# A change to a kernel

A Trainium2 kernel in raw Bass. Each change is traced through the code before it is run; then its result is given, and at the end why.

## The inputs

From the reference program:

~~~python
D_MODEL = 1024
BATCH = 1
SEQ = 1024
DEPTH = 1
GRID_W = 64
HEAD_DIM = 64
D_MIX = D_MODEL
A_HEADS = 8
A_KV_HEADS = 2
B_HEADS = 8
A_WIDTH = A_HEADS * HEAD_DIM
A_KV_WIDTH = A_KV_HEADS * HEAD_DIM
B_WIDTH = B_HEADS * HEAD_DIM
SPLITS = (A_WIDTH, A_KV_WIDTH, A_KV_WIDTH, A_WIDTH, B_WIDTH, B_WIDTH, B_WIDTH, B_WIDTH)
D_IN = sum(SPLITS)
Q_BLOCK = 128
AXIS_DIM = HEAD_DIM // 2
ROPE_PAIRS = AXIS_DIM // 2
ROPE_THETA = 10000.0
NA_KH = 8
NA_KW = 16
NA_COL_BLOCK = 16
NA_BAND = NA_COL_BLOCK + NA_KW
EPS = 1e-6
D_DN = 512
DN_HEADS = 4
DN_HEAD_DIM = 128
CONV_WIDTH = 4
CHUNK = 64
D_ATT = 512
ATT_HEADS = 8
ATT_HEAD_DIM = 64
DILATED_PATTERNS = ((128, 1), (512, 4), (2048, 16))
N_BUCKETS = 32
MAX_DISTANCE = 2048
D_MIX_2 = D_DN + D_ATT
D_IN_2 = 4 * D_DN + 2 * DN_HEADS + 4 * D_ATT
_drawn_inputs = setup_inputs
def setup_inputs(seed=0):
    out = dict(first_inputs(seed))
    for name, value in second_inputs(seed + 1).items():
        if name != "x":
            out[name + "_2"] = value
    return out
def setup_inputs(seed=0):
    import zlib
    import numpy as np
    out = dict(_drawn_inputs(seed))
    spreads = {}
    factors = {'norm_gain': 8.0,
     'q_norm_a': 8.0,
     'k_norm_a': 8.0,
     'na_rpb': 8.0,
     'q_norm_w_2': 8.0,
     'k_norm_w_2': 8.0,
     'rel_bias_2': 3.013}
    for name, (base, spread) in spreads.items():
        noise = np.random.default_rng([zlib.crc32(name.encode()), seed]).standard_normal(out[name].shape)
        drawn = base * np.exp(spread * noise) if base else spread * noise
        out[name] = __import__('jax').numpy.asarray(drawn.astype(out[name].dtype))
    for name, factor in factors.items():
        out[name] = (out[name] * factor).astype(out[name].dtype)
    return out
~~~

## The kernel

This version passes the check below. Parts that the changes do not touch are left out, as marked.

~~~python
from contextlib import ExitStack
import numpy as np
import concourse.bass as bass
from concourse import mybir
F32 = mybir.dt.float32
F32R = mybir.dt.float32r
ACT = mybir.ActivationFunctionType
ALU = mybir.AluOpType
AX = mybir.AxisListType
P = 128
SEQ = 1024
NT = SEQ // P
D = 1024
KT = D // P
HD = 64
EPS = 1e-6
NEG = -1.0e30
A_HEADS, A_KV, B_HEADS = 8, 2, 8
GROUP = A_HEADS // A_KV
D_IN = 3328
QA0, KA0, VA0, GA0, QB0, KB0, VB0, GB0 = 0, 512, 640, 768, 1280, 1792, 2304, 2816
GRID_W, ROWS = 64, 16
NA_KH, NA_KW = 8, 16
RIDX = 2 * NA_KH - 1
CIDX = 2 * NA_KW - 1
NA_LINE = 2 * GRID_W
# ... lines 27 to 30 left out
ATT_HEADS = 8
# ... lines 32 to 35 left out
class Kit:
    def __init__(self, nc, ctx, clears=True, side="left"):
        self.nc, self.ctx, self.owned, self.side = nc, ctx, [], side
        if clears:
            ctx.callback(self.retire)
    def retire(self):
        if self.owned:
            self.nc.clear_and_free_semaphores(self.owned)
            self.nc.all_engine_barrier()
    def sb(self, name, shape, dt=F32):
        return self.ctx.enter_context(self.nc.sbuf_tensor(name, shape, dt, side=self.side))
    def psum(self, name, shape=(P, 8, 512)):
        return self.ctx.enter_context(self.nc.psum_tensor(name, list(shape), F32))
    def sem(self, name):
        self.owned.append(self.nc.alloc_semaphore(name))
        return self.owned[-1]
    def sems(self, name, n):
        return [self.sem(f"{name}{i}") for i in range(n)]
def rows(ap, t, c0=0, c1=None):
    return ap[t * P:(t + 1) * P, c0:c1 if c1 is not None else ap.shape[1]]
class Part:
    def __init__(self, sync, gpsimd, tensor, scalar, vector, s, weights=None):
        self.weights = weights
        self.sync, self.gpsimd, self.tensor, self.scalar, self.vector, self.s = sync, gpsimd, tensor, scalar, vector, s
class Turner:
    def __init__(self, nc, k, tag, h, ident, hT_hi, hT_lo, ps, banks, h_ready):
        self.nc, self.ident, self.ps, self.banks = nc, ident, ps, banks
        self.hT_hi, self.hT_lo, self.h_of, self.h_ready = hT_hi, hT_lo, h, h_ready
        self.half_transposed = k.sem(tag + "half_transposed")
        self.hi_ready = k.sem(tag + "hi_ready")
        self.lo_ready = k.sem(tag + "lo_ready")
    def turn(self, pe, t):
        pe.wait_ge(self.h_ready, t + 1)
        for half in range(2):
# ... lines 70 to 79 left out
        for half in range(2):
# ... lines 81 to 84 left out
        for half in range(2):
# ... lines 86 to 90 left out
class Norm(Turner):
    def __init__(self, nc, k, tag, x_dram, gain_dram, ident, hT_hi, hT_lo, ps, x_ring, h_ring, gain):
        super().__init__(nc, k, tag, lambda t: h_ring[t % 2], ident, hT_hi, hT_lo, ps, (6, 7), k.sem(tag + "h_ready"))
        self.x_dram, self.gain_dram = x_dram, gain_dram
        self.x, self.h, self.gain = x_ring, h_ring, gain
        self.stat = k.sb(tag + "stat", [P, 4, NT])
        self.x_loaded = k.sems(tag + "x_loaded", len(x_ring))
        self.gain_loaded = k.sem(tag + "gain_loaded")
        self.squares_summed = k.sem(tag + "squares_summed")
        self.var_ready = k.sem(tag + "var_ready")
        self.std_ready = k.sem(tag + "std_ready")
        self.rstd_ready = k.sem(tag + "rstd_ready")
# ... lines 103 to 134 left out
class Chunk:
    def __init__(self, col0, width, by, chan=False, dst=None, spill=None, at=0, silu=False, scale=None,
                 before=None, more=0, more_dst=None):
        self.col0, self.width, self.by, self.chan, self.dst = col0, width, by, chan, dst
        self.spill, self.at, self.silu, self.scale = spill, at, silu, scale
        self.before = before
        self.more, self.more_dst = more, more_dst
        self.total = width + more
        self.jobs = 2 * (width // P) if chan else NT
class Projection:
    RING = 3
    LAG = 3
    def __init__(self, nc, k, tag, w_dram, chunks, hT_hi, hT_lo, ps, norm, more=0, banks=(0, 1, 2, 3, 4, 5)):
        self.norm, self.banks = norm, banks
        self.nc, self.w_dram, self.chunks, self.hi, self.lo, self.ps = nc, w_dram, chunks, hT_hi, hT_lo, ps
        self.raw = k.sb(tag + "w_raw", [P, KT, CW + more])
        self.w_hi = k.sb(tag + "w_hi", [P, 2, KT, CW + more], F32R)
        self.gains = k.sb(tag + "gains", [P, 2, HD]) if more else None
        self.w_lo = k.sb(tag + "w_lo", [P, 2, KT, CW + more], F32R)
# ... lines 154 to 159 left out
        self.job_done = k.sem(tag + "job_done")
        self.emptied = {"act": k.sem(tag + "emptied_by_act"), "dve": k.sem(tag + "emptied_by_dve")}
        self.stored = k.sems(tag + "stored", self.RING)
        self.jobs = []
# ... lines 164 to 193 left out
    def sync(self, sp, also=None):
# ... lines 195 to 226 left out
    def gpsimd(self, pool, first=2, end=None):
        for c in range(first, len(self.chunks) if end is None else end):
            self.split_lo(pool, self.nc.gpsimd, c)
    def multiply(self, pe, c, j, between=None):
        ch, n = self.chunks[c], self.number[c, j]
        w_hi, w_lo = self.w_hi[:, c % 2], self.w_lo[:, c % 2]
# ... lines 233 to 261 left out
    def empty(self, eng, by, c, j):
        ch, n = self.chunks[c], self.number[c, j]
        eng.wait_ge(self.job_done, n + 1)
# ... lines 265 to 332 left out
class QueryTurns:
    def __init__(self, nc, g, k, ps, bank):
        self.nc, self.g, self.ps, self.bank = nc, g, ps, bank
        self.units = [(t, h) for t in range(NT) for h in range(A_HEADS)]
        self.hi = k.sb("a_q_hi", [P, 2, 4 * P], F32R)
        self.lo = k.sb("a_q_lo", [P, 2, 4 * P], F32R)
        self.twice = k.sb("a_q_twice", [P, 2, 4, 2, HD])
        self.doubled = k.sem("a_q_doubled")
        self.transposed = k.sem("a_q_transposed")
        self.hi_ready = k.sem("a_q_hi_ready")
        self.lo_ready = k.sem("a_q_lo_ready")
        self.scores_ready = k.sem("a_scores_ready")
    def double(self, pool, grp):
# ... lines 346 to 349 left out
        self.nc.gpsimd.tensor_copy(self.twice[:, grp % 2, :, :, :],
                                   src.unsqueeze(2).to_broadcast([P, 4, 2, HD])).then_inc(self.doubled, 1)
# ... lines 352 to 359 left out
    def high(self, act, grp):
        act.wait_ge(self.transposed, grp + 1)
        if grp >= 2:
            act.wait_ge(self.scores_ready, 4 * (grp - 1))
        self.nc.scalar.copy(self.hi[:, grp % 2, :], self.ps[:, self.bank, :]).then_inc(self.hi_ready, 1)
    def low(self, dve, grp):
        dve.wait_ge(self.hi_ready, grp + 1)
        self.nc.vector.tensor_tensor(self.lo[:, grp % 2, :], self.ps[:, self.bank, :], self.hi[:, grp % 2, :].bitcast(F32),
                                     ALU.subtract).then_inc(self.lo_ready, 1)
def project_1_part(nc, g, k, ps, hT_hi, hT_lo, q_turns):
# ... lines 370 to 383 left out
    pr = Projection(nc, k, "p1_", g.w_in, chunks, hT_hi, hT_lo, ps, norm)
# ... lines 385 to 400 left out
    k_transposed = k.sem("k_transposed")
    kk_ready = k.sem("kk_ready")
    KEYS_AT, QUERIES_AT = 8, 10
    def sync(sp):
# ... lines 405 to 420 left out
        W = 4 * RIDX * NA_LINE
        for i in range(2):
            band = bass.AP(tensor=g.na_lines.tensor, offset=i * GRID_W * W + GRID_W - 1,
                           ap=[[W - 1, GRID_W], [NA_LINE, 4 * RIDX], [1, GRID_W]])
            sp.dma_start(g.na_table[i * GRID_W:(i + 1) * GRID_W, :, :], band).then_inc(na_loaded, 16)
        pr.sync(sp)
    def gpsimd(pool):
        pr.gpsimd(pool, 2, KEYS_AT + 1)
        pool.wait_ge(roped, NT)
        for n in range(2 * A_KV):
            kv, half = n // 2, n % 2
            if n >= 2:
                pool.wait_ge(k_transposed, n - 1)
            src = qkv[:, 4 * half:4 * half + 4, 512 + kv * HD:512 + (kv + 1) * HD]
            nc.gpsimd.tensor_copy(k_twice[:, n % 2, :, :, :],
                                  src.unsqueeze(2).to_broadcast([P, 4, 2, HD])).then_inc(k_doubled, 1)
        pr.gpsimd(pool, KEYS_AT + 1, QUERIES_AT + 1)
        for grp in range(2):
            q_turns.double(pool, grp)
        pr.gpsimd(pool, QUERIES_AT + 1)
    def tensor(pe):
        pe.wait_ge(g.ident_loaded, 32)
        pr.first_tensor(pe)
        for c in range(2, len(chunks)):
# ... lines 445 to 448 left out
            if c == QUERIES_AT:
                pe.wait_ge(kk_ready, 2 * A_KV)
                q_turns.turn(pe, 0)
    def turn_keys(pe, n):
# ... lines 453 to 458 left out
        last.then_inc(k_transposed, 1)
    def scalar(act):
        pr.first_scalar(act)
        for c in range(2, len(chunks)):
            pr.split_hi(act, c + 1)
            pr.empty_chunk(act, "act", c)
            if c == 3:
                act.wait_ge(var_ready, 1)
                nc.scalar.activation(stat[:, 1, :], stat[:, 0, :], ACT.Sqrt).then_inc(std_ready, 1)
    def vector(dve):
# ... lines 469 to 515 left out
        for n in range(2 * A_KV):
            kv, half = n // 2, n % 2
            dve.wait_ge(k_transposed, n + 1)
            both = g.kk[:, kv, half * 512:half * 512 + 512]
            step(nc.vector.tensor_copy(both, ps[:, 6 + n % 2, :]))
            lo = g.kk[HD:P, kv, half * 512:half * 512 + 512]
            nc.vector.tensor_tensor(lo, ps[HD:P, 6 + n % 2, :], lo.bitcast(F32), ALU.subtract).then_inc(kk_ready, 1)
        for c in range(len(chunks)):
            if c == len(chunks) - 1:
                q_turns.low(dve, 0)
            pr.empty_chunk(dve, "dve", c)
# ... lines 527 to 533 stand in the diff
    n_groups = n_units // 4
    q_hi, q_lo = q_turns.hi, q_turns.lo
# ... lines 536 to 543 stand in the diff
    fold_loaded = k.sem("a_fold_loaded")
    v_hi_ready = k.sem("a_v_hi_ready")
    v_lo_ready = k.sem("a_v_lo_ready")
    q_lo_ready, scores_ready = q_turns.lo_ready, q_turns.scores_ready
# ... lines 548 to 551 left out
    pt_lo_ready = k.sem("a_pt_lo_ready")
    values_done = k.sem("a_values_done")
    out_t_ready = k.sem("a_out_t_ready")
    folded = k.sem("a_folded")
    recip_ready = k.sem("a_recip_ready")
    out_stored = k.sem("a_out_stored")
    def sync(sp):
        sp.wait_ge(before.s["k_transposed"], 2 * A_KV)
        sp.dma_start(fold[:, :], g.fold_d).then_inc(fold_loaded, 16)
# ... lines 561 to 568 stand in the diff
            grp, i = u // 4, u % 4
            pe.wait_ge(q_lo_ready, grp + 1)
            if u >= 2:
                pe.wait_ge(prob_ready, u - 1)
            else:
                pe.wait_ge(pr.emptied["dve"], pr.emptied_before(len(pr.jobs) - 2 * (1 - u), "dve"))
            for half in range(2):
                keys = g.kk[:, h // GROUP, half * 512:half * 512 + 512]
                bank = ps[:, 2 * (u % 2) + half, :]
                nc.tensor.matmul(bank, q_hi[:, grp % 2, i * P:(i + 1) * P], keys, start=True, stop=False)
                last = nc.tensor.matmul(bank, q_lo[:, grp % 2, i * P:(i + 1) * P], keys, start=False, stop=True)
            last.then_inc(scores_ready, 1)
        def turn_probs(u):
            pe.wait_ge(prob_ready, u + 1)
            for half in range(2):
                if u >= 1:
                    pe.wait_ge(pt_lo_ready, 2 * u + half - 1)
                for j in range(4):
                    c = 4 * half + j
                    last = nc.tensor.transpose(ps[:, 4 + half, j * P:(j + 1) * P],
                                               prob(u)[:, c // 2, (c % 2) * P:(c % 2) * P + P], g.ident[:, :])
                last.then_inc(half_transposed, 1)
        def values(grp, tiles):
            kv = units[4 * grp][1] // GROUP
            if tiles[0] == 0:
                pe.wait_ge(pt_lo_ready, 8 * (grp + 1))
                pe.wait_ge(v_lo_ready, kv + 1)
                if grp >= 1:
# ... lines 597 to 607 stand in the diff
            pe.wait_ge(out_t_ready, grp + 1)
            if grp == 0:
                pe.wait_ge(fold_loaded, 16)
# ... lines 611 to 616 left out
        q_turns.turn(pe, 1)
# ... lines 618 to 634 left out
    def vector(dve):
        def split_v(kv):
            v0 = 640 + kv * HD
            src = g.qkv_a[:, :, v0:v0 + HD]
            nc.vector.tensor_copy(v[:, kv, :, 0, :], src).then_inc(v_hi_ready, 1)
            dve.wait_ge(v_hi_ready, kv + 1)
            nc.vector.tensor_tensor(v[:, kv, :, 1, :], src, v[:, kv, :, 0, :].bitcast(F32),
                                    ALU.subtract).then_inc(v_lo_ready, 1)
        def row_max(u):
            dve.wait_ge(scores_ready, u + 1)
            s = ps[:, 2 * (u % 2):2 * (u % 2) + 2, :].rearrange("p b n -> p (b n)")
            nc.vector.tensor_reduce(stat[:, 0, u:u + 1], s, AX.X, ALU.max, negate=True).then_inc(max_ready, 1)
        def probs_low(u, half):
            grp, i = u // 4, u % 4
            dve.wait_ge(pt_hi_ready, 2 * u + half + 1)
            nc.vector.tensor_tensor(part(pt_lo, grp, half, i), ps[:, 4 + half, :].rearrange("p (c q) -> p c q", c=4),
                                    part(pt_hi, grp, half, i).bitcast(F32), ALU.subtract).then_inc(pt_lo_ready, 1)
        def copy_out(grp):
            dve.wait_ge(values_done, grp + 1)
# ... lines 654 to 669 left out
        for u in range(n_units + 7):
            grp = u // 4
            if u + 1 < n_units:
                row_max(u + 1)
            if u % 4 == 0 and grp + 1 < n_groups:
                q_turns.low(dve, grp + 1)
# ... lines 676 to 678 left out
                store(grp - 2)
            if u < n_units:
                probs_low(u, 0)
# ... lines 682 to 687 stand in the diff
            if u >= 2:
                act.wait_ge(half_transposed, 2 * (u - 1))
            s = ps[:, 2 * (u % 2):2 * (u % 2) + 2, :].rearrange("p b (c n) -> p (b c) n", c=2)
            nc.scalar.activation(prob(u), s, ACT.Exp, bias=stat[:, 0, u:u + 1],
                                 accum_out=stat[:, 1, u:u + 1]).then_inc(prob_ready, 1)
        def probs_high(u, half):
            grp, i = u // 4, u % 4
            if i == 0 and half == 0 and grp >= 3:
                act.wait_ge(values_done, grp - 2)
            act.wait_ge(half_transposed, 2 * u + half + 1)
            nc.scalar.copy(part(pt_hi, grp, half, i),
                           ps[:, 4 + half, :].rearrange("p (c q) -> p c q", c=4)).then_inc(pt_hi_ready, 1)
        q_turns.high(act, 0)
        exponentials(0)
        q_turns.high(act, 1)
        act.wait_ge(pr.job_done, len(pr.jobs))
        for u in range(n_units):
            probs_high(u, 0)
            probs_high(u, 1)
            if u + 1 < n_units:
# ... lines 708 to 715 stand in the diff
        q_turns = QueryTurns(nc, g, k, ps, 6)
        with ExitStack() as early_ctx:
            early = Kit(nc, early_ctx, clears=False)
            hT_hi = early.sb("hT_hi", [P, KT, SEQ], F32R)
# ... lines 720 to 726 stand in the diff
            project.sync(sp)
            attend.sync(sp)
        @block.gpsimd
        def _(pool):
            project.gpsimd(pool)
            attend.gpsimd(pool)
        @block.tensor
        def _(pe):
            project.tensor(pe)
            attend.tensor(pe)
        @block.scalar
        def _(act):
            project.scalar(act)
            attend.scalar(act)
        @block.vector
# ... lines 742 to 765 stand in the diff
    prob_ready = k.sem("b_prob_ready")
    turned_first = k.sem("b_turned_first")
    turned_second = k.sem("b_turned_second")
# ... lines 769 to 779 left out
    def send(sp, p, r0, r1):
        sp.wait_ge(out_stored, 2 * (ROWS * p + r1))
        for i in range(2):
            h = 2 * p + i
            dst = g.out_b[:, h * HD:(h + 1) * HD].rearrange("(r c) d -> c r d", c=GRID_W)[:, r0:r1, :]
            sp.dma_start(dst, out[i * HD:(i + 1) * HD, p % 2, r0:r1, :]).then_inc(pair_sent[p % 2], 16)
    def sync(sp):
# ... lines 787 to 789 left out
        for p in range(PAIRS):
            if 0 < p < 3:
                ws.load(sp, 2 * p + 2)
                ws.load(sp, 2 * p + 3)
# ... lines 794 to 817 stand in the diff
            nc.tensor.matmul(ps[:, u % 2, :], q_diag[:, u % 4, 0, :], hi, start=True, stop=False)
            nc.tensor.matmul(ps[:, u % 2, :], q_diag[:, u % 4, 0, :], lo, start=False, stop=False)
            nc.tensor.matmul(ps[:, u % 2, :], q_diag[:, u % 4, 1, :], hi, start=False, stop=True).then_inc(scores_ready, 1)
        def turn_probs(u):
            _, _, tiles, c0 = window(units[u][1])
# ... lines 823 to 858 left out
        pe.wait_ge(max_ready, n_units)
        op.turn(pe, 0)
        values(n_units - 1)
    def vector(dve):
        def bias_and_max(u):
            p, r = units[u]
            first = window(r)[0] - r + NA_KH - 1
            dve.wait_ge(scores_ready, u + 1)
# ... lines 867 to 878 left out
        def store(u):
            p, r = units[u]
# ... lines 881 to 883 left out
            dve.wait_ge(out_ready, u + 1)
            if r == 0 and p >= 2:
                dve.wait_ge(pair_sent[p % 2], 32)
# ... lines 887 to 901 stand in the diff
            if u % ROWS == 4 and u // ROWS + 1 < PAIRS:
                keys_low(u // ROWS + 1)
            if u % 6 == 5 and u // 6 < KT:
# ... lines 905 to 909 left out
            if u + 2 < n_units:
# ... lines 911 to 913 left out
    def scalar(act):
# ... lines 915 to 919 left out
        def empty_first(u):
# ... lines 921 to 923 left out
            nc.scalar.copy(prob_t[:, u % 2, 0:2 * P], ps[:, 2 * (u % 2) + 2, 0:2 * P]).then_inc(pt_first_ready, 1)
        def empty_second(u):
            n = window(units[u][1])[2] - 2
            act.wait_ge(turned_second, u + 1)
            nc.scalar.copy(prob_t[:, u % 2, 2 * P:(2 + n) * P], ps[:, 2 * (u % 2) + 3, 0:n * P]).then_inc(pt_second_by[1], 1)
# ... lines 929 to 936 stand in the diff
            if u % ROWS == 2 and u // ROWS + 1 < PAIRS:
                keys_high(u // ROWS + 1)
            if u % 6 == 3 and u // 6 < KT:
                ws.split_hi(act, nc.scalar.copy, u // 6)
# ... lines 941 to 943 left out
            if u + 2 < n_units:
# ... lines 945 to 947 left out
class WeightSplit:
    def __init__(self, nc, k, tag, w_dram, w_hi, w_lo, raw=None, other=None):
        self.nc, self.w_dram, self.hi, self.lo = nc, w_dram, w_hi, w_lo
        self.raw = k.sb(tag + "raw", [P, 2, D]) if raw is None else raw
        self.counted = 0 if other is None else KT
        self.loaded = k.sems(tag + "loaded", 2) if other is None else other.loaded
        self.hi_ready = k.sem(tag + "hi_ready") if other is None else other.hi_ready
        self.lo_ready = k.sem(tag + "lo_ready") if other is None else other.lo_ready
# ... lines 956 to 959 left out
    def split_hi(self, eng, copy, kt):
        eng.wait_ge(self.loaded[kt % 2], 8 * self.counted + 16 * (kt // 2 + 1))
        copy(self.hi[:, kt, :], self.raw[:, kt % 2, :]).then_inc(self.hi_ready, 1)
    def split_lo(self, eng, ops, kt):
        eng.wait_ge(self.hi_ready, self.counted + kt + 1)
        ops.tensor_tensor(self.lo[:, kt, :], self.raw[:, kt % 2, :], self.hi[:, kt, :].bitcast(F32),
                                     ALU.subtract).then_inc(self.lo_ready, 1)
class OutProjection:
    def __init__(self, nc, k, tag, g, ps, w_hi, w_lo, mixed, mixed_ready, hi, lo, other=None):
        self.nc, self.g, self.ps, self.w_hi, self.w_lo = nc, g, ps, w_hi, w_lo
        self.mixed, self.mixed_ready = mixed, mixed_ready
        self.swaps = False
        self.hi, self.lo = hi, lo
        self.counted = 0 if other is None else 2 * NT
        self.half_turned = k.sem(tag + "half_turned") if other is None else other.half_turned
        self.hi_ready = k.sem(tag + "mT_hi_ready") if other is None else other.hi_ready
        self.lo_ready = k.sem(tag + "mT_lo_ready") if other is None else other.lo_ready
        self.job_done = k.sem(tag + "job_done") if other is None else other.job_done
        self.job_emptied = k.sem(tag + "job_emptied") if other is None else other.job_emptied
    def turn(self, pe, t):
        for half in range(2):
# ... lines 981 to 989 left out
    def multiply(self, pe, t):
        pe.wait_ge(self.lo_ready, self.counted + 2 * t + 2)
        for half in range(2):
# ... lines 993 to 996 left out
            for kt in range(KT):
                hi, lo = self.hi[:, t % 2, kt, :], self.lo[:, t % 2, kt, :]
# ... lines 999 to 1001 left out
            last.then_inc(self.job_done, 1)
# ... lines 1003 to 1013 left out
    def split_hi(self, act, t):
        for half in range(2):
            n = 2 * t + half
            act.wait_ge(self.half_turned, self.counted + n + 1)
            if n >= 4:
                act.wait_ge(self.job_done, self.counted + 2 * (t - 1))
            self.nc.scalar.copy(self.part(self.hi, n), self.turned(n)).then_inc(self.hi_ready, 1)
    def split_lo(self, dve, t):
        for half in range(2):
            n = 2 * t + half
            dve.wait_ge(self.hi_ready, self.counted + n + 1)
            self.nc.vector.tensor_tensor(self.part(self.lo, n), self.turned(n), self.part(self.hi, n).bitcast(F32),
                                         ALU.subtract).then_inc(self.lo_ready, 1)
    def add_half(self, dve, t, half, y, x):
        n = 2 * t + half
        cols = slice(half * 512, half * 512 + 512)
        dve.wait_ge(self.job_done, self.counted + n + 1)
# ... lines 1031 to 1033 left out
        for half in range(2):
            self.add_half(dve, t, half, y, x)
class BiasLine:
    LINE = SEQ + P
    def __init__(self, k, nc, line_dram, onehot_d, rel_d, ps, banks, onehot_at, line_at):
        self.nc, self.line_dram, self.onehot_d, self.rel_d, self.ps = nc, line_dram, onehot_d, rel_d, ps
        self.banks = banks
        self.onehot = self.piece(onehot_at, 33)
        self.line = self.piece(line_at, ATT_HEADS)
        self.rel = k.sb("bl_rel", [33, ATT_HEADS])
        self.loaded = k.sem("bl_loaded")
        self.third_ready = k.sem("bl_third_ready")
        self.third_copied = k.sem("bl_third_copied")
        self.stored = k.sem("bl_stored")
# ... lines 1048 to 1062 left out
    def vector(self, dve):
        for p in range(3):
            dve.wait_ge(self.third_ready, p + 1)
            self.nc.vector.tensor_copy(self.line[:, p, :],
                                       self.ps[0:ATT_HEADS, self.banks[p % 2], 0:self.LINE // 3]).then_inc(self.third_copied, 1)
class Gates:
    def __init__(self, nc, g, k):
        self.nc, self.g = nc, g
        self.ab = k.sb("d_ab", [P, 2, DN_HEADS])
        self.beta, self.gg, self.cumulated, self.egc, self.be = (k.sb(n, [P, NT, DN_HEADS]) for n in
                                                          ("d_beta", "d_g", "d_gc", "d_egc", "d_be"))
        self.loaded = k.sem("gates_loaded")
        self.by_act = k.sem("gates_by_act")
        self.by_dve = k.sem("gates_by_dve")
        self.softplus_ready = k.sem("gates_softplus_ready")
        self.g_ready = k.sem("gates_g_ready")
        self.gc_summed = k.sem("gates_gc_summed")
        self.gc_ready = k.sem("gates_gc_ready")
        self.egc_ready = k.sem("gates_egc_ready")
        self.be_ready = k.sem("gates_be_ready")
        self.sent = k.sem("gates_sent")
        self.r = g.ba[:, :, :].rearrange("p t e -> p (t e)")[:, 0:NT * DN_HEADS]
    def share(self, t, upper, ps, bank):
        self.upper, self.ps, self.bank = upper, ps, bank
# ... lines 1087 to 1101 left out
    def scalar(self, act):
        sc = self.sc
        act.wait_ge(self.by_dve, 1)
        self.nc.scalar.activation(sc[:, 0], self.g.ba[:, :, 0:DN_HEADS], ACT.Exp, scale=-1.0).then_inc(self.by_act, 1)
        act.wait_ge(self.loaded, 32)
        self.nc.scalar.activation(sc[:, 6, 0, :], self.ab[:, 0, :], ACT.Exp).then_inc(self.by_act, 1)
        act.wait_ge(self.softplus_ready, 1)
        self.nc.scalar.activation(sc[:, 4], sc[:, 3], ACT.Exp).then_inc(self.by_act, 1)
        act.wait_ge(self.softplus_ready, 2)
        self.nc.scalar.activation(sc[:, 5], sc[:, 4], ACT.Ln).then_inc(self.by_act, 1)
# ... lines 1112 to 1153 left out
def project_part(nc, g, k, ps, w_hi, w_lo, gates, near, send):
# ... lines 1155 to 1202 left out
    def conv_chunk(i):
        def before(act, j):
# ... lines 1205 to 1218 left out
    pr = Projection(nc, k, "p2_", g.w_in2, chunks, w_hi, w_lo, ps, turner, more=8, banks=(3, 6, 7, 0, 1, 2))
# ... lines 1220 to 1222 left out
    def sync(sp, delta):
# ... lines 1224 to 1236 left out
                sp.wait_ge(y_stored[t % 2], 16 * (t // 2))
                sp.wait_ge(h_ready, t - 1)
            sp.dma_start(y[:, t % 2, :], rows(g.x, t)).then_inc(x_loaded[t % 2], 16)
        def store(t):
            sp.wait_ge(y_ready, t + 1)
            sp.dma_start(rows(g.x1, t), y[:, t % 2, :]).then_inc(y_stored[t % 2], 16)
        sp.wait_ge(near.s["k_lo_ready"], 4)
        load_gate(0)
        load_gate(1)
        send(sp, 3, 0, ROWS // 2)
        for i in range(2):
            sp.wait_ge(near.s["sent"][i], (64, 64)[i])
        load_b(0)
        load_b(1)
        send(sp, 3, ROWS // 2, ROWS)
        load_x(0)
        load_x(1)
        sp.wait_ge(near.s["max_ready"], 64)
        sp.dma_start(final_gain, g.final_gain).then_inc(gains_loaded, 16)
        sp.dma_start(gain2, g.gain2).then_inc(gains_loaded, 16)
        sp.wait_ge(near.s["sent"][1], 96)
# ... lines 1258 to 1281 left out
    def gpsimd(pool):
        def mix(t):
            pool.wait_ge(gate_loaded[t % 2], 16 * (t // 2 + 1))
            nc.gpsimd.tensor_tensor(gate[:, t % 2, 0:512], att_tok[:, t, 0:512], gate[:, t % 2, 0:512],
                                    ALU.mult).then_inc(mixed_a_ready, 1)
            pool.wait_ge(b_loaded[t % 2], 16 * (t // 2 + 1))
            gate_b = gate[:, t % 2, 512:D]
            if t < 2:
                gate_b = gate_b.rearrange("p (n c) -> p n c", n=2)
            nc.gpsimd.tensor_tensor(gate_b, early_b[t] if t < 2 else out_b[:, t % 2, :], gate_b,
                                    ALU.mult).then_inc(mixed_b_ready, 1)
        for t in range(NT):
            mix(t)
            if t == 4:
                pr.gpsimd(pool, 0, 1)
        pr.gpsimd(pool, 1, 6)
        pool.wait_ge(line.stored, 16)
        nc.gpsimd.memset(conv_in[:, :, 0:3], 0.0).then_inc(pads_zeroed, 1)
        pr.gpsimd(pool, 6)
    def tensor(pe):
# ... lines 1302 to 1308 left out
        for t in range(NT):
            if t == 1:
                pe.wait_ge(near.s["out_stored"], 128)
# ... lines 1312 to 1341 left out
    def scalar(act):
# ... lines 1343 to 1372 left out
        act.wait_ge(op.job_done, 2 * NT)
# ... lines 1374 to 1498 left out
    pr.l2_ready = l2_ready
    pr.l2_summed, pr.out = l2_summed, op
    pr.first = First(op, gate_loaded, b_loaded, x_loaded, near.weights)
    return Part(sync, gpsimd, tensor, scalar, vector, {}), pr
def delta_part(nc, g, k, ps, gates, projection):
# ... lines 1504 to 1516 left out
    S = k.sb("d_S", [P, H4, P])
# ... lines 1518 to 1622 left out
    def tensor(pe, following):
        class front:
            @staticmethod
            def keys(t):
# ... lines 1627 to 1718 left out
        class rec:
# ... lines 1720 to 1746 left out
            def attend(t):
# ... lines 1748 to 1758 left out
    def vector(dve, following):
        class front:
# ... lines 1761 to 1767 left out
            def keys(t):
# ... lines 1769 to 1840 left out
        class rec:
# ... lines 1842 to 1859 left out
            def attend(t):
# ... lines 1861 to 1878 left out
    def scalar(act, following):
        class front:
# ... lines 1881 to 1918 left out
            def keys(t):
# ... lines 1920 to 1958 left out
        class rec:
# ... lines 1960 to 1968 left out
            def attend(t):
# ... lines 1970 to 1979 left out
    def gpsimd(pool, following):
# ... lines 1981 to 1984 left out
        class front:
# ... lines 1986 to 1989 left out
            def keys(t):
# ... lines 1991 to 2046 left out
        class rec:
# ... lines 2048 to 2063 left out
            def attend(t):
# ... lines 2065 to 2082 left out
ORDER = (7, 0, 6, 1, 5, 2, 4, 3)
def causal_part(nc, g, k, ps, w_hi, w_lo, delta):
    units = [(h, i) for h in range(ATT_HEADS) for i in ORDER]
    n_units = len(units)
    PREP_AT = (0, 1, 3, 4)
    PREP_BANK = 3
    v, table, kk, q_hi, q_lo = g.c_v, g.c_table, g.c_kk, g.c_q_hi, g.c_q_lo
    prob, prob_t, twice = g.c_prob, g.c_prob_t, g.c_twice
# ... lines 2091 to 2097 left out
    high_ready = k.sem("c_high_ready")
    low_ready = k.sem("c_low_ready")
    scores_ready = k.sem("c_scores_ready")
# ... lines 2101 to 2173 left out
    def tensor(pe, out):
# ... lines 2175 to 2241 left out
        pe.wait_ge(max_ready, n_units)
# ... lines 2243 to 2245 left out
    def vector(dve, out):
        def low(h, part):
            bank = prep_bank(h, part)
            dve.wait_ge(high_ready, 4 * h + part + 1)
            if part < 2:
                dst = half_of(kk, h, part)[HD:P, :]
                nc.vector.tensor_tensor(dst, ps[HD:P, bank, :], dst.bitcast(F32), ALU.subtract).then_inc(low_ready, 1)
            else:
                nc.vector.tensor_tensor(half_of(q_lo, h, part), ps[:, bank, :], half_of(q_hi, h, part).bitcast(F32),
                                        ALU.subtract).then_inc(low_ready, 1)
        def bias_and_max(u):
            h, i = units[u]
            width = P * blocks(u)
            dve.wait_ge(scores_ready, u + 1)
# ... lines 2260 to 2266 left out
        def empty(u):
            for piece, (first, end) in enumerate(pieces(u)):
                n = turn_number[u, piece]
                if emptier(u, piece) == "dve":
# ... lines 2271 to 2273 left out
                    nc.vector.tensor_copy(prob_t[:, u % 3, first * P:end * P],
                                          ps[:, 4 + n % 2, 0:(end - first) * P]).then_inc(pt_by["dve"], 1)
# ... lines 2276 to 2310 left out
    def scalar(act, out):
        def high(h, part):
            act.wait_ge(prep_turned, 4 * h + part + 1)
            if h >= 2:
                act.wait_ge(scores_ready, NT * (h - 1))
            dst = half_of(kk if part < 2 else q_hi, h, part)
            nc.scalar.copy(dst, ps[:, prep_bank(h, part), :]).then_inc(high_ready, 1)
# ... lines 2318 to 2322 left out
        def empty(u):
            for piece, (first, end) in enumerate(pieces(u)):
                n = turn_number[u, piece]
                if emptier(u, piece) == "act":
# ... lines 2327 to 2329 left out
                    nc.scalar.copy(prob_t[:, u % 3, first * P:end * P],
                                   ps[:, 4 + n % 2, 0:(end - first) * P]).then_inc(pt_by["act"], 1)
# ... lines 2332 to 2349 left out
class First:
    def __init__(self, op, gate_loaded, b_loaded, x_loaded, weights):
        self.op, self.gate_loaded, self.b_loaded, self.x_loaded, self.weights = op, gate_loaded, b_loaded, x_loaded, weights
class Out2:
    pass
def out_2_part(nc, g, k, ps, w_hi, w_lo, causal, first):
# ... lines 2356 to 2410 left out
    def gpsimd(pool):
        steps = 0
        def step(op_):
            nonlocal steps
            steps += 1
            op_.then_inc(dn_step, 1)
            pool.wait_ge(dn_step, steps)
        pool.wait_ge(fac_ready, 1)
        pool.wait_ge(norm_loaded, 16)
        for t in range(NT):
            if t < 2:
                pool.wait_ge(causal.s["max_ready"], N - NT * (1 - t))
            m = mixed[:, t % 2, 0:512].rearrange("p (h c) -> p h c", h=DN_HEADS)
            src = g.vT[:, :, t * P:(t + 1) * P]
            if t >= 2:
                pool.wait_ge(op.half_turned, op.counted + 2 * (t - 1))
            step(nc.gpsimd.tensor_tensor(m, src, fac[:, 3, t, :].unsqueeze(2).to_broadcast([P, DN_HEADS, DK]), ALU.mult))
            step(nc.gpsimd.tensor_tensor(m, m, norm_w[:, :].unsqueeze(1).to_broadcast([P, DN_HEADS, DK]), ALU.mult))
            pool.wait_ge(z_loaded[t % 2], LOADED + 32 * (t // 2 + 1))
            nc.gpsimd.tensor_tensor(mixed[:, t % 2, 0:512], mixed[:, t % 2, 0:512], z[:, t % 2, :],
                                    ALU.mult).then_inc(dn_mixed, 1)
# ... lines 2432 to 2441 left out
    def scalar(act):
        for t in range(NT):
            op.split_hi(act, t)
# ... lines 2445 to 2469 left out
    def vector(dve):
        op.split_lo(dve, 0)
        for t in range(NT):
            if t + 1 < NT:
                op.split_lo(dve, t + 1)
            if t + 2 < NT:
                mix(dve, t + 2)
            dve.wait_ge(x_loaded[t % 2], LOADED + 16 * (t // 2 + 1))
            if t >= 2:
                dve.wait_ge(y_stored[t % 2], 16 * (t // 2))
            op.add_residual(dve, t, y[:, t % 2, :], x[:, t % 2, :])
    out = Out2()
# ... lines 2482 to 2494 stand in the diff
        g.vT = values.sb("vT", [P, 4, SEQ])
        heads_ctx = ctx.enter_context(ExitStack())
        heads = Kit(nc, heads_ctx, clears=False, side="right")
        with ExitStack() as turned:
            t = Kit(nc, turned, clears=False, side="right")
            g.mT_hi = t.sb("o1_mT_hi", [P, 2, KT, P], F32R)
            g.mT_lo = t.sb("o1_mT_lo", [P, 2, KT, P], F32R)
        g.kT = heads.sb("kT", [P, 4, SEQ])
        g.qT = heads.sb("qT", [P, 4, SEQ])
        with ExitStack() as early_ctx:
            early = Kit(nc, early_ctx, clears=False)
            gates = g.gates
            project, projection = project_part(nc, g, early, ps, w_hi, w_lo, gates, near, send)
# ... lines 2508 to 2510 left out
        with ExitStack() as delta_ctx:
            early = Kit(nc, delta_ctx, clears=False)
# ... lines 2513 to 2517 left out
        w_hi = k.sb("w_out2_hi", [P, KT, D], F32R)
        w_lo = k.sb("w_out2_lo", [P, KT, D], F32R)
# ... lines 2520 to 2622 left out
def build(nc, g):
# ... lines 2624 to 2629 left out
    with ExitStack() as top:
# ... lines 2631 to 2641 left out
        g.ident_loaded = whole.sem("ident_loaded")
        near_ctx = ExitStack()
        first = Kit(nc, near_ctx, clears=False, side="right")
# ... lines 2645 to 2660 stand in the diff
    ang_r = (t // GRID_W).astype(np.float32)[:, None] * inv[None]
    ang_c = (t % GRID_W).astype(np.float32)[:, None] * inv[None]
    ang = np.concatenate([ang_r, ang_r, ang_c, ang_c], -1)
# ... lines 2664 to 2666 left out
    q = np.arange(GRID_W)[:, None]
    kc = np.arange(GRID_W)[None]
    start = np.clip(q - NA_KW // 2, 0, GRID_W - NA_KW)
# ... lines 2670 to 2713 left out
~~~

## The check

Each version is built for the chip and then run in the instruction-level simulator with its race detector on. The run must end, and the outputs must be finite and agree with the reference within bounds. A version can fail by a data race, a semaphore race, a deadlock, NaN or inf, wrong values, a read of memory that it has not written, or a refusal by the build. The simulator fills memory that was never written with NaN and refuses most reads of bytes that still belong to an earlier tile. The race detector takes semaphore waits and drains, with what follows from them, as order. Queue order serves between TensorE's matmuls and transposes, except in the row-tile case below; on another engine it does not order a compute instruction's write after an earlier compute instruction's read, whatever the distance. It also counts as data races, when nothing orders them, two engines on one PSUM bank and 32-partition quadrant, reads included; two matmuls from different row tiles of one tiling mode into one bank and quadrant; and two Pool instructions in which different Q7 cores both read or both write the same 16 partitions, the cores being counted from each operand's start partition. A wait on an engine's compute instruction covers its earlier compute instructions. Most reads of SBUF or PSUM bytes last written under another tensor's name are refused, padding included.

## Change 1, to the kernel above

~~~diff
--- before.py
+++ after.py
@@ -527,7 +527,7 @@
     part = Part(sync, gpsimd, tensor, scalar, vector, {"k_transposed": k_transposed, "kk_ready": kk_ready})
     part.projection = pr
     return part
-def attention_a_part(nc, g, k, ps, q_turns, before):
+def attention_a_part(nc, g, k, ps, q_turns, before, pt_1, front):
     pr = before.projection
     units = q_turns.units
     n_units = len(units)
@@ -536,8 +536,8 @@
     v = k.sb("a_v", [P, A_KV, NT, 2, HD], F32R)
     def prob(u):
         return g.tok[:, 4 * (u % 2):4 * (u % 2) + 4, 768:1024]
-    pt_hi = k.sb("a_pt_hi", [P, 3, NT, 4 * P], F32R)
-    pt_lo = k.sb("a_pt_lo", [P, 3, NT, 4 * P], F32R)
+    pt_hi, pt_lo = ([k.sb(f"a_pt_{n}0", [P, NT, 4 * P], F32R), mid, k.sb(f"a_pt_{n}2", [P, NT, 4 * P], F32R)]
+                    for n, mid in zip(("hi", "lo"), pt_1))
     out_t = k.sb("a_out_t", [P, 4 * P])
     fold = k.sb("a_fold", [P, HD])
     stat = k.sb("a_stat", [P, 3, n_units])
@@ -561,8 +561,9 @@
     def gpsimd(pool):
         for grp in range(2, n_groups):
             q_turns.double(pool, grp)
+        front.gpsimd(pool)
     def part(t, grp, half, i):
-        return t[:, grp % 3, 4 * half:4 * half + 4, i * P:(i + 1) * P]
+        return t[grp % 3][:, 4 * half:4 * half + 4, i * P:(i + 1) * P]
     def tensor(pe):
         def scores(u):
             t, h = units[u]
@@ -597,11 +598,11 @@
                     pe.wait_ge(out_stored, grp)
             for c in tiles:
                 if c >= 1:
-                    nc.tensor.matmul(ps[0:HD, 7, :], v[:, kv, c, 0, :], pt_lo[:, grp % 3, c, :], start=False, stop=False)
+                    nc.tensor.matmul(ps[0:HD, 7, :], v[:, kv, c, 0, :], pt_lo[grp % 3][:, c, :], start=False, stop=False)
                 last = nc.tensor.matmul(ps[:, 7, :], v[:, kv, c, :, :].rearrange("p a d -> p (a d)"),
-                                        pt_hi[:, grp % 3, c, :], start=(c == 0), stop=(c == NT - 1))
+                                        pt_hi[grp % 3][:, c, :], start=(c == 0), stop=(c == NT - 1))
                 if c == 0:
-                    nc.tensor.matmul(ps[0:HD, 7, :], v[:, kv, c, 0, :], pt_lo[:, grp % 3, c, :], start=False, stop=False)
+                    nc.tensor.matmul(ps[0:HD, 7, :], v[:, kv, c, 0, :], pt_lo[grp % 3][:, c, :], start=False, stop=False)
             if tiles[-1] == NT - 1:
                 last.then_inc(values_done, 1)
         def turn_back(grp):
@@ -682,6 +683,10 @@
                 probs_low(u, 1)
             if 1 <= u <= A_KV:
                 split_v(u - 1)
+            if u == n_units - 1:
+                front.zero(dve)
+            if u == n_units + 2:
+                front.vector(dve)
     def scalar(act):
         def exponentials(u):
             act.wait_ge(max_ready, u + 1)
@@ -708,8 +713,10 @@
                 exponentials(u + 1)
             if u % 4 == 3 and u // 4 + 2 < n_groups:
                 q_turns.high(act, u // 4 + 2)
+        act.wait_ge(values_done, n_groups - 2)
+        front.scalar(act)
     return Part(sync, gpsimd, tensor, scalar, vector, {})
-def stage_first(nc, g):
+def stage_first(nc, g, near):
     with ExitStack() as ctx:
         k = Kit(nc, ctx)
         ps = k.psum("f_ps")
@@ -720,7 +727,12 @@
             hT_lo = early.sb("hT_lo", [P, KT, SEQ], F32R)
             project = project_1_part(nc, g, early, ps, hT_hi, hT_lo, q_turns)
             k.owned += early.owned
-        attend = attention_a_part(nc, g, k, ps, q_turns, project)
+        with ExitStack() as pt_ctx:
+            aside = Kit(nc, pt_ctx, clears=False, side="right")
+            pt_1 = [aside.sb(f"a_pt_{n}1", [P, NT, 4 * P], F32R) for n in ("hi", "lo")]
+        front = NearFront(nc, g, near)
+        front.signals(k)
+        attend = attention_a_part(nc, g, k, ps, q_turns, project, pt_1, front)
         block = ctx.enter_context(nc.Block())
         @block.sync
         def _(sp):
@@ -742,24 +754,66 @@
         def _(dve):
             project.vector(dve)
             attend.vector(dve)
-def neighbourhood_part(nc, g, k, ps, w_hi, w_lo):
+    return front
+class NearFront:
+    SLOTS = 4
+    W = NA_KH * GRID_W
+    def __init__(self, nc, g, k):
+        self.nc, self.g, self.k = nc, g, k
+        self.q_diag = k.sb("b_q_diag", [P, self.SLOTS, 2, P], F32R)
+        self.k_hi = k.sb("b_k_hi", [P, 2, SEQ], F32R)
+        self.k_lo = k.sb("b_k_lo", [P, 2, SEQ], F32R)
+        self.prob = k.sb("b_prob", [P, 2, self.W + 2 * GRID_W])
+        self.prob_t = k.sb("b_prob_t", [P, 2, 5 * P])
+    def signals(self, k):
+        self.zeroed = k.sem("b_zeroed")
+        self.placed = k.sem("b_first_placed")
+        self.high_ready = k.sem("b_first_high_ready")
+        self.low_ready = k.sem("b_first_low_ready")
+    def place(self, pool, u, placed, count):
+        p, r = u // ROWS, u % ROWS
+        for i in range(2):
+            half = slice(i * HD, (i + 1) * HD)
+            q = self.g.qbT[half, p, r * GRID_W:(r + 1) * GRID_W]
+            hi = self.q_diag[half, u % self.SLOTS, 0, half]
+            self.nc.gpsimd.tensor_copy(hi, q).then_inc(placed, 1)
+            pool.wait_ge(placed, count + 2 * i + 1)
+            self.nc.gpsimd.tensor_tensor(self.q_diag[half, u % self.SLOTS, 1, half], q, hi.bitcast(F32),
+                                         ALU.subtract).then_inc(placed, 1)
+            pool.wait_ge(placed, count + 2 * i + 2)
+    def keys_high(self, p):
+        return self.nc.scalar.copy(self.k_hi[:, p % 2, :], self.g.kbT[:, p, :])
+    def keys_low(self, p):
+        return self.nc.vector.tensor_tensor(self.k_lo[:, p % 2, :], self.g.kbT[:, p, :], self.k_hi[:, p % 2, :].bitcast(F32),
+                                            ALU.subtract)
+    def gpsimd(self, pool):
+        pool.wait_ge(self.zeroed, 2)
+        for u in range(self.SLOTS):
+            self.place(pool, u, self.placed, 4 * u)
+    def scalar(self, act):
+        self.keys_high(0).then_inc(self.high_ready, 1)
+    def zero(self, dve):
+        prob = self.prob
+        self.nc.vector.memset(prob[:, :, :], 0.0).then_inc(self.zeroed, 1)
+        dve.wait_ge(self.zeroed, 1)
+        self.nc.vector.tensor_copy(self.q_diag[:, :, :, :].rearrange("p n a c -> p (n a) c"),
+                                   prob[:, 0, 0:P].unsqueeze(1).to_broadcast([P, 2 * self.SLOTS, P])).then_inc(self.zeroed, 1)
+    def vector(self, dve):
+        dve.wait_ge(self.high_ready, 1)
+        self.keys_low(0).then_inc(self.low_ready, 1)
+def neighbourhood_part(nc, g, k, ps, w_hi, w_lo, front):
     ws = WeightSplit(nc, k, "b_w_", g.w_out, w_hi, w_lo)
     PAIRS = B_HEADS // 2
     units = [(p, r) for p in range(PAIRS) for r in range(ROWS)]
     n_units = len(units)
     W = NA_KH * GRID_W
     v = k.sb("b_v", [P, NT, 512])
-    q_diag = k.sb("b_q_diag", [P, 4, 2, P], F32R)
-    k_hi = k.sb("b_k_hi", [P, 2, SEQ], F32R)
-    k_lo = k.sb("b_k_lo", [P, 2, SEQ], F32R)
+    q_diag, k_hi, k_lo, prob, prob_t = front.q_diag, front.k_hi, front.k_lo, front.prob, front.prob_t
     k_hi_ready = k.sem("b_k_hi_ready")
     k_lo_ready = k.sem("b_k_lo_ready")
-    prob = k.sb("b_prob", [P, 2, W + 2 * GRID_W])
-    prob_t = k.sb("b_prob_t", [P, 2, 5 * P])
     out = k.sb("b_out", [P, 2, ROWS, HD])
     stat = k.sb("b_stat", [P, 3, n_units])
     v_loaded = k.sem("b_v_loaded")
-    q_zeroed = k.sem("b_q_zeroed")
     q_placed = k.sem("b_q_placed")
     scores_ready = k.sem("b_scores_ready")
     max_ready = k.sem("b_max_ready")
@@ -794,24 +848,17 @@
             if p < PAIRS - 1:
                 send(sp, p, 0, ROWS)
     def gpsimd(pool):
-        pool.wait_ge(q_zeroed, 2)
-        for u, (p, r) in enumerate(units):
-            if u >= 4:
-                pool.wait_ge(scores_ready, u - 3)
-            for i in range(2):
-                half = slice(i * HD, (i + 1) * HD)
-                q = g.qbT[half, p, r * GRID_W:(r + 1) * GRID_W]
-                hi = q_diag[half, u % 4, 0, half]
-                nc.gpsimd.tensor_copy(hi, q).then_inc(q_placed, 1)
-                pool.wait_ge(q_placed, 4 * u + 2 * i + 1)
-                nc.gpsimd.tensor_tensor(q_diag[half, u % 4, 1, half], q, hi.bitcast(F32), ALU.subtract).then_inc(q_placed, 1)
-                pool.wait_ge(q_placed, 4 * u + 2 * i + 2)
+        for u in range(front.SLOTS, n_units):
+            pool.wait_ge(scores_ready, u - front.SLOTS + 1)
+            front.place(pool, u, q_placed, 4 * (u - front.SLOTS))
     def tensor(pe, op):
         def scores(u):
             p, r = units[u]
             r0 = window(r)[0]
-            pe.wait_ge(q_placed, 4 * u + 4)
-            pe.wait_ge(k_lo_ready, p + 1)
+            if u >= front.SLOTS:
+                pe.wait_ge(q_placed, 4 * (u - front.SLOTS) + 4)
+            if p >= 1:
+                pe.wait_ge(k_lo_ready, p)
             if u >= 2:
                 pe.wait_ge(max_ready, u - 1)
             hi, lo = (t[:, p % 2, r0 * GRID_W:r0 * GRID_W + W] for t in (k_hi, k_lo))
@@ -887,15 +934,8 @@
             nc.vector.tensor_scalar(out[:, p % 2, r, :], ps[:, 6 + u % 2, 0:HD], stat[:, 2, u:u + 1],
                                     None, ALU.mult).then_inc(out_stored, 2)
         def keys_low(p):
-            dve.wait_ge(k_hi_ready, p + 1)
-            nc.vector.tensor_tensor(k_lo[:, p % 2, :], g.kbT[:, p, :], k_hi[:, p % 2, :].bitcast(F32),
-                                    ALU.subtract).then_inc(k_lo_ready, 1)
-        nc.vector.memset(prob[:, :, :], 0.0).then_inc(q_zeroed, 1)
-        dve.wait_ge(q_zeroed, 1)
-        nc.vector.tensor_copy(q_diag[:, :, :, :].rearrange("p n a c -> p (n a) c"),
-                              prob[:, 0, 0:P].unsqueeze(1).to_broadcast([P, 8, P])).then_inc(q_zeroed, 1)
-        keys_low(0)
-        dve.wait_ge(q_zeroed, 2)
+            dve.wait_ge(k_hi_ready, p)
+            front.keys_low(p).then_inc(k_lo_ready, 1)
         bias_and_max(0)
         bias_and_max(1)
         for u in range(n_units):
@@ -929,8 +969,7 @@
         def keys_high(p):
             if p >= 2:
                 act.wait_ge(scores_ready, ROWS * (p - 1))
-            nc.scalar.copy(k_hi[:, p % 2, :], g.kbT[:, p, :]).then_inc(k_hi_ready, 1)
-        keys_high(0)
+            front.keys_high(p).then_inc(k_hi_ready, 1)
         exponentials(0)
         exponentials(1)
         for u in range(n_units):
@@ -2482,13 +2521,13 @@
     out.sync, out.gpsimd, out.tensor, out.scalar, out.vector = sync, gpsimd, tensor, scalar, vector
     out.turn, out.mix, out.factors, out.factors_end, out.root = op.turn, mix, factors, factors_end, root
     return out
-def stage_second(nc, g, w_hi, w_lo, out_weights, near_ctx):
+def stage_second(nc, g, w_hi, w_lo, out_weights, near_ctx, front):
     with ExitStack() as ctx:
         k = Kit(nc, ctx)
         ps = k.psum("s_ps")
         with ExitStack() as early_ctx:
             early = Kit(nc, early_ctx, clears=False)
-            near, send = neighbourhood_part(nc, g, early, ps, w_hi, w_lo)
+            near, send = neighbourhood_part(nc, g, early, ps, w_hi, w_lo, front)
             k.owned += early.owned
         near_ctx.close()
         values = Kit(nc, ctx, clears=False, side="right")
@@ -2645,16 +2684,14 @@
         g.na_table = first.sb("na_table", [P, 4 * RIDX, GRID_W])
         g.qbT = first.sb("qbT", [P, 4, SEQ])
         g.kbT = first.sb("kbT", [P, 4, SEQ])
-        with ExitStack() as keys_ctx:
-            keys = Kit(nc, keys_ctx, side="right")
-            g.kk = keys.sb("kk", [P, A_KV, SEQ], F32R)
-            stage_first(nc, g)
+        g.kk = first.sb("kk", [P, A_KV, SEQ], F32R)
+        front = stage_first(nc, g, first)
         g.gates = Gates(nc, g, whole)
         out_weights = ExitStack()
         both = Kit(nc, out_weights, clears=False)
         w_hi = both.sb("w_out_hi", [P, KT, D], F32R)
         w_lo = both.sb("w_out_lo", [P, KT, D], F32R)
-        stage_second(nc, g, w_hi, w_lo, out_weights, near_ctx)
+        stage_second(nc, g, w_hi, w_lo, out_weights, near_ctx, front)
 def shape_constants():
     t = np.arange(SEQ)
     inv = (np.float32(10000.0) ** (-np.arange(16, dtype=np.float32) * np.float32(2.0 / 32))).astype(np.float32)
~~~

### Trace

1. The hunks, in the diff's order.
   - `attention_a_part` takes `pt_1` and `front`.
   - `pt_hi`/`pt_lo` turn from one three-slot tensor each into lists of three tensors. Slot 1 comes from `pt_1`, on the right side.
   - The attention's `gpsimd` gains `front.gpsimd`. `part` and `values` index the lists.
   - `vector` gains `front.zero` at u = 63 and `front.vector` at u = 66. `scalar` ends with a wait on `values_done` and `front.scalar`.
   - `stage_first` allocates and closes `a_pt_hi1`/`a_pt_lo1`, then builds `NearFront` (`b_q_diag`, `b_k_hi`, `b_k_lo`, `b_prob`, `b_prob_t`) and four semaphores.
   - `neighbourhood_part` uses these buffers. `q_zeroed` goes. `q_placed`, `k_hi_ready` and `k_lo_ready` are renumbered, and pair 0 of the keys and units 0 to 3 of the queries leave it.
   - `stage_second` passes `front`. `kk` moves into `first` and lives until `near_ctx.close()`.

2. Slot indexing. Group 4 gives 4 % 3 = 1, so `t[1][:, 4*half:4*half+4, i*P:(i+1)*P]`, which is [128, 4, 128] as before. `pt_hi[grp % 3][:, c, :]` is [128, 512], one bank of moving columns. Shapes and dtypes are unchanged, so this closes.

3. Does the overlay fit? `a_pt_hi1` and `a_pt_lo1` take 8 * 512 * 4 = 16384 B each, 32768 B together. `NearFront` takes 4096 (`q_diag`) + 8192 (`k_hi`) + 8192 (`k_lo`) + 5120 (`prob`) + 5120 (`prob_t`) = 30720 B. The new tensors lie inside the old pair's span. In the first attention stage the slot tensors still add up to 96 KiB. In the near stage, front's 30 KiB move from left to right and `kk` adds 8 KiB. The near total cannot be formed from the printed lines.

4. Does `front.zero` overwrite slot 1 while it is live? Slot 1 serves groups 1, 4, 7, 10 and 13. Its last reader is `values(13, ...)`, whose last matmul raises `values_done` to 14. `copy_out(grp)` waits for `values_done >= grp + 1`. The lines that place `copy_out` are left out. The loop ends at u = 70 and group 15 must be copied by then. With a period of four units, `copy_out(13)` falls at u = 62 or earlier, so DVE has waited for 14 before u = 63. At c = 7 the `pt_lo` matmul precedes the counted `pt_hi` matmul, and the Trainium skill's TensorE page says that matmuls complete in program order. The zeroing is ordered.

5. ACT's `keys_high(0)` writes `k_hi`, inside old `a_pt_hi1`. It comes after `act.wait_ge(values_done, n_groups - 2)`, which is 14, so it follows group 13. `keys_low(0)` on DVE comes after `high_ready >= 1`, and it writes `k_lo`, which straddles `a_pt_hi1` and `a_pt_lo1`; the same order covers both. Could ACT wait on PE in a cycle? PE's group 13 values need `pt_lo_ready >= 112`, and ACT has issued every `probs_high` by then. `front.vector` at u = 66 itself waits only for ACT's copy, which waits for group 13. No cycle appears.

6. `front.gpsimd` waits for `zeroed >= 2`: the memset gives 1, the copy into `q_diag` gives 2. The copy waits for 1 first, so it reads written zeros under the name `b_prob`. `to_broadcast([P, 8, P])` matches the destination [128, 8, 128]. In `place`, u = 0 waits for 1, 2, 3, 4, and u = 3 waits for 13 to 16, against increments of four per unit. The reads of `qbT` follow DVE's wait chain through ACT's `pt_hi_ready`, which covers the projection's emptying on both engines. Pool touches SBUF only. This closes.

7. `q_placed` in the second stage. At u = 4 Pool waits for `scores_ready >= 1`, places with count 0 and reaches 4; PE waits for 4 * 0 + 4 = 4. At u = 20 the count is 64 and PE waits for 68. At u = 63 the count is 236 and PE waits for 240. Units 0 to 3 lean on the end of the first stage, where `Kit.retire` has `all_engine_barrier()`. The count closes.

8. `k_hi_ready` and `k_lo_ready`. ACT calls `keys_high(u // ROWS + 1)` at u = 2, 18, 34, for p = 1, 2, 3, so `k_hi_ready` ends at 3. DVE's `keys_low` at u = 4, 20, 36 waits for `k_hi_ready >= p`, that is 1, 2, 3, and each raises `k_lo_ready` by one. PE waits for `k_lo_ready >= p` when p >= 1, that is 1, 2, 3. Inside the part everything agrees, with a final value of 3 where it used to be 4.

9. Who else waits on `k_lo_ready`? `project_part`'s `sync` holds `sp.wait_ge(near.s["k_lo_ready"], 4)`. No hunk touches it. Could a fourth increment exist? `keys_low(0)` with `.then_inc(k_lo_ready, 1)` is deleted. Its replacement is `self.keys_low(0).then_inc(self.low_ready, 1)`, on `b_first_low_ready`, a different semaphore. The condition `u // ROWS + 1 < PAIRS` with PAIRS = 4 stops at p = 3. The dictionary that fills `near.s` is in lines left out, and the diff does not alter it. The key names the semaphore `k_lo_ready`, whose old maximum of 4 equals the awaited constant. The new maximum is 3, so SP waits for ever.

10. What hangs behind it? After that wait SP has `load_gate(0)`, `load_gate(1)`, `send(sp, 3, ...)`, `load_b`, `load_x` and the gain loads. Pool's `mix(0)` waits for `gate_loaded[0] >= 16`, which never comes. The first out-projection never gets its mixed input, and the kernel cannot end. Nothing on SP's queue can pass the wait.

11. Other shared counts. `near.s["max_ready"], 64` and `near.s["out_stored"], 128` rest on 64 units and hold. `near.s["sent"]` is untouched.

12. A possible earlier race. With 32 KiB less on the left, `a_out_t`, `a_fold` and `a_stat` lie lower, over other projection buffers. `fold` is loaded after `k_transposed >= 4`, before the projection ends. From the start of `a_q_hi`, 12 KiB of query buffers plus 64 KiB of `hT` reach 76 KiB. `fold` now sits near 86 KiB if nothing unseen lies before it. The projection's allocations there are left out, so no race can be shown.

13. Ranking. The semaphore count of step 9 fails on every schedule: three increments against a wait for four. The layout question of step 12 stays open and would be met earlier if real. The overlay of slot 1 is ordered by `values_done >= 14`. The forecast is that SP stops at `near.s["k_lo_ready"]` and the run never ends.

Verdict before the run: it deadlocks (chance of passing: 3 in 100).

### Result

The version failed with a data race.

~~~text
RaceCondition: Single-core race (core 0)
WRITE(a_fold) without proper synchronization with prior op READ(p1_w_hi) which is PE instruction #1936, but this WRITE is only synchronized with PE instructions through #1904. The current op is SDMA packets on HWDGE queue of SP (qSPDynamicHW) engines 0,1,2,3,4,5,6,7,8,9,10,11,12,13,14,15 (#78 on engine 0).
Prior Instruction I-2351 :  PE Matmult out=[dt.float32@f_ps_set+2560:[[4096, 128], [1, 512]]] in=[dt.float32r@hT_lo_set+2560:[[8192, 128], [1, 512]], dt.float32r@p1_w_hi_set+512:[[4096, 128], [1, 128]]] start_tensor_calc=False stop_tensor_calc=False tile_size=(128, 128) tile_position=(0, 0) 
Current Instruction I-198 :  SP DMACopy wait:S[k_transposed]>=4 out=[dt.float32@a_fold_set:[[64, 128], [1, 64]]] in=[dt.float32@c_fold_set:[[64, 128], [1, 64]]] queue=qSPDynamicHW mode=Copy oob_is_err=True cce_op=AluOpType.bypass single_packet=False ant_dge_precooked=True  update:S[a_fold_loaded]+=16
~~~

## Trying a fix

The message names SP's load into `a_fold`, guarded by `k_transposed >= 4`, against PE instruction #1936, a projection matmul reading `p1_w_hi`; that WRITE is ordered only after #1904. Slot 1 moved right, so the four remaining left slot tensors and `a_v` take 64 + 8 KiB. With `a_out_t`, `fold` starts 74 KiB behind the query buffers instead of 106, now over `p1_w_hi`. PE transposes keys before later chunks finish reading it. The load must follow the last projection job: `pr.job_done >= len(pr.jobs)`, the count ACT already uses. Waiting there keeps the new layout. `a_stat` and `a_out_t` also move, but are written after scores and values, which follow those jobs on PE. Step 9's separate fault also needs mending: the three remaining `keys_low` calls cannot satisfy SP's wait for 4.

~~~diff
--- before.py
+++ after.py
@@ -557,5 +557,5 @@
     out_stored = k.sem("a_out_stored")
     def sync(sp):
-        sp.wait_ge(before.s["k_transposed"], 2 * A_KV)
+        sp.wait_ge(pr.job_done, len(pr.jobs))
         sp.dma_start(fold[:, :], g.fold_d).then_inc(fold_loaded, 16)
     def gpsimd(pool):
@@ -1280,5 +1280,5 @@
             sp.wait_ge(y_ready, t + 1)
             sp.dma_start(rows(g.x1, t), y[:, t % 2, :]).then_inc(y_stored[t % 2], 16)
-        sp.wait_ge(near.s["k_lo_ready"], 4)
+        sp.wait_ge(near.s["k_lo_ready"], 3)
         load_gate(0)
         load_gate(1)
~~~

PE raises `job_done` after its last weight reads, so `fold` can no longer overtake #1936. PE needs `fold_loaded` only in `turn_back(0)`, after those jobs, so no cycle arises. The count of 3 still marks the last read of `kbT` by `keys_low`. No space is added. The main risk is hidden: 30 KiB of near buffers left the left side, so second-stage tensors may overlay other live ones. Chance of passing: 57 in 100.

The patched version passed the check.

The patched version passes, so `a_fold` no longer races and no stalled wait is left; it was not run on a chip. The `job_done` wait cures the fault. It gives up the overlap of the `fold` load with the projection's last jobs. No run tested the `k_lo_ready` hunk alone; it rests on counting three increments. The forecast's hidden layout fault did not show.

## Why change 1 failed

The rule is the checker's: queue order on PE says nothing to SP, so a DMA into reused bytes that PE has read needs a wait or a barrier that covers their last use. In the original kernel the `k_transposed` wait likely sufficed only because `a_fold` lay 32 KiB higher.

For the second fault: a wait for at least a count passes only if the increments that remain in the program add up to that count.

A chip would be exposed to the race too: the overview page of the Trainium skill calls unsynced concurrent access to the same memory a real hazard. The DMA can replace weights before a matmul uses them, or a later weight split can overwrite `fold` (not run).

The trace in hindsight. Step 12 stopped too early. It noted that `fold` is loaded "before the projection ends" and then closed with "no race can be shown". The printed constructor allocates `self.raw`, `self.w_hi` and `self.w_lo` in the left region being reused, and `fold` had just moved down towards them. The printed `tensor` loop turns the queries at `QUERIES_AT` and runs on to `len(chunks)`, so `k_transposed >= 4` could not cover the last weight reads. The question needed was which buffers are still read after that wait, whatever the exact byte.

Step 13 ranked the semaphore count first, although it said the layout fault "would be met earlier if real", and the verdict named a deadlock where the run met a data race. Steps 8 to 10 had counted rightly to a second fault. The failing run stopped before reaching it, and the patched version waits for 3, so no run showed it by itself.

To carry over. When a change shrinks or moves a buffer in a region that reuses closed tensors, recompute the offset of every tensor allocated after it. Then check that each one's first write is ordered after the last read and write of whatever now lies beneath it.
